# A change to a kernel

A Trainium2 kernel in raw Bass. Each change is traced through the code before it is run; then its result is given, and at the end why.

## The inputs

From the reference program:

~~~python
D_MODEL = 2048
BATCH = 1
SEQ = 256
DEPTH = 1
DEC_BATCH = 8
DEC_SEQ = 4
PAST_LEN = 1024
PAGE_SIZE = 128
HEAD_DIM = 64
D_MIX = D_MODEL
D_ATT = D_MIX // 4
D_SSD = D_MIX // 2
D_LRU = D_MIX - D_ATT - D_SSD
H_ATT = D_ATT // HEAD_DIM
H_SSD = D_SSD // HEAD_DIM
SSD_GROUPS = 2
SSD_STATE = 128
SSD_CHUNK = 128
CONV_W = 4
SSD_CONV_DIM = D_SSD + 2 * SSD_GROUPS * SSD_STATE
LRU_BLOCKS = D_LRU // HEAD_DIM
LRU_BW = D_LRU // LRU_BLOCKS
LRU_C = 8.0
D_FF = ((8 * D_MODEL // 3 + 127) // 128) * 128
Q_BLOCK = 128
RMS_EPS = 1e-6
IN_SIZES = (D_ATT, D_ATT, D_ATT, H_ATT, D_SSD, SSD_CONV_DIM, H_SSD, D_LRU, D_LRU)
N_IN = sum(IN_SIZES)
kernel_name = "hymba_fox_ssd_rglru_macaron_step"
F32 = jnp.float32
~~~

The reference program's inputs, by name, type and shape:

~~~text
x_prompt: float32 [1, 256, 2048]
x_sample: float32 [8, 4, 2048]
cache_k: float32 [1, 80, 128, 8, 64]
cache_v: float32 [1, 80, 128, 8, 64]
cache_logf: float32 [1, 80, 128, 8]
page_table: int32 [8, 8]
state_ssd: float32 [1, 8, 16, 64, 128]
state_ssd_conv: float32 [1, 8, 3, 1536]
state_lru: float32 [1, 8, 512]
state_lru_conv: float32 [1, 8, 3, 512]
ffn1_norm: float32 [1, 2048]
ffn1_w_gate: float32 [1, 2048, 5504]
ffn1_w_up: float32 [1, 2048, 5504]
ffn1_w_down: float32 [1, 5504, 2048]
mix_norm: float32 [1, 2048]
w_in: float32 [1, 2048, 5144]
fox_b_f: float32 [1, 8]
ssd_conv_w: float32 [1, 4, 1536]
ssd_conv_b: float32 [1, 1536]
ssd_dt_bias: float32 [1, 16]
ssd_a_log: float32 [1, 16]
ssd_d: float32 [1, 16]
ssd_norm: float32 [1, 1024]
lru_conv_w: float32 [1, 4, 512]
lru_conv_b: float32 [1, 512]
lru_w_a: float32 [1, 8, 64, 64]
lru_b_a: float32 [1, 512]
lru_w_x: float32 [1, 8, 64, 64]
lru_b_x: float32 [1, 512]
lru_lambda: float32 [1, 512]
w_out: float32 [1, 2048, 2048]
ffn2_norm: float32 [1, 2048]
ffn2_w_gate: float32 [1, 2048, 5504]
ffn2_w_up: float32 [1, 2048, 5504]
ffn2_w_down: float32 [1, 5504, 2048]
final_norm: float32 [2048]
~~~

## The kernel

This version passes the check below. Parts that the changes do not touch are left out, as marked.

~~~python
from contextlib import ExitStack
import numpy as np
import concourse.bass as bass
from concourse import mybir
F32 = mybir.dt.float32
F32R = mybir.dt.float32r
I32 = mybir.dt.int32
ACT = mybir.ActivationFunctionType
ALU = mybir.AluOpType
AX = mybir.AxisListType
P = 128
D = 2048
KT = D // P
NP_, ND, NT = 256, 8, 4
NS = ND * NT
N = NP_ + NS
DFF = 5504
FT = DFF // P
GROUPS = (15, 15, 13)
HG = max(GROUPS)
EPS = 1e-6
H_ATT, H_SSD, HD, ST = 8, 16, 64, 128
PAGE, PAGES = 128, 8
PAST = PAGE * PAGES
POOLP = 80
VRING = 4
SEGW = 3 * P + NS
CW = 4
HC = CW - 1
XBC, DSSD, DLRU = 1536, 1024, 512
XT_, LT_ = XBC // P, DLRU // P
LRU_C = 8.0
O_Q, O_K, O_V, O_F, O_Z = 0, 512, 1024, 1536, 1544
O_XBC, O_DT, O_G, O_U = 2568, 4104, 4120, 4632
BIG = 1.0e30
MIX = 1
IN_TILES, OUT_TILES = 41, 32
LOADS = 4
R_CW, R_CB, R_LW, R_LB, R_BA, R_BX, R_LAM, R_NRM = 0, 48, 60, 76, 80, 84, 88, 92
NPAR = 100
AT = {}
class Plan:
    def __init__(self, nc, at, end):
        self.nc, self.at, self.end = nc, at, end
    def __call__(self, name, shape, dtype=F32):
        size = 4 * int(np.prod(shape[1:]))
        t = self.nc.alloc_sbuf_tensor_at(name, list(shape), dtype, offset=self.at)
        AT[name] = self.at
        self.at += -(-size // 32) * 32
        assert self.at <= self.end, (name, self.at, self.end)
        return t
def build(nc, I, O):
    ctx = ExitStack()
    sems = {}
    def sem(name):
        if name not in sems:
            sems[name] = ctx.enter_context(nc.semaphore(name))
        return sems[name]
# ... lines 59 to 77 left out
    XAT = fixed.at
    xT = fixed("xT", [P, KT, N])
    ARENA = fixed.at
    ffn = Plan(nc, ARENA, SB1)
    h_hi = ffn("h_hi", [P, HG, N], F32R)
    h_lo = ffn("h_lo", [P, HG, N], F32R)
    sg = ffn("sg", [P, 2, N])
    hm = ffn("hm", [P, 2, N])
    fin = Plan(nc, ARENA, SB1)
    mix = Plan(nc, XAT, SB1)
    kpage = mix("kpage", [P, 4, 512])
    qblk = mix("qblk", [P, 4, 4, 32])
    vpage = mix("vpage", [P, VRING, 512])
    kts = mix("kts", [P, 2, 512])
    bias = mix("bias", [P, PAST])
    assert mix.at == AT["vpage"] + 2 * VRING * 2048
    vpages = Plan(nc, AT["vpage"], mix.at)("vpages", [P, 2 * VRING, 512])
    ps = mix("ps", [P, PAST + NS])
    att_o = ps[:, 0:512]
# ... lines 97 to 101 left out
    masks = mix("masks", [P, 2, NS])
    A1 = mix.at
    pid = mix("pid", [1, ND * PAGES], I32)
    lfo = mix("lfo", [P, 3, H_ATT])
# ... lines 106 to 109 left out
    sc48 = mix("sc48", [P, 3, N])
    nat = mix("nat", [P, 3, 144])
    nat_e = mix("nat_e", [P, 48])
    negc = mix("negc", [P, N])
# ... lines 114 to 133 left out
    LATE = mix.at
    xsT = mix("xsT", [P, 12, N])
    attT = mix("attT", [P, 4, N])
    uT = mix("uT", [P, 4, N])
    gT = mix("gT", [P, 4, N])
    pro = Plan(nc, LATE, SB1)
    xnat = pro("xnat", [P, 3, D])
    gnat = pro("gnat", [64, P])
    pnat = pro("pnat", [NPAR, P])
    early = Plan(nc, LATE, SB1)
    lfp = early("lfp", [64, PAGE, H_ATT])
    sfx = early("sfx", [64, H_ATT, PAGE + 1])
    later = early("later", [64, 64])
    hin = Plan(nc, AT["attT"], AT["gnat"])
    histn = hin("histn", [HC * ND, 16 * P])
    h0n = hin("h0n", [ND, DLRU])
    ep = Plan(nc, XAT, A1)
    lru_r = ep("lru_r", [P, 4, N])
    lru_i = ep("lru_i", [P, 4, N])
    assert ep.at <= AT["vpage"]
    ep = Plan(nc, ARENA, A1)
    xsn = ep("xsn", [P, 3, DSSD])
    bnat = ep("bnat", [P, 3, 256])
    cbm = ep("cbm", [P, 2, SEGW])
    zT = ep("zT", [P, 8, N])
    lst = ep("lst", [P, 4, 9])
    lseg = ep("lseg", [P, 2, SEGW])
    mseg = ep("mseg", [P, 2, SEGW])
    sst = ep("sst", [P, 2, 512])
    hout = Plan(nc, AT["vpage"], ARENA)("hout", [P, 2, 512])
    bexp = Plan(nc, AT["xn_hi"] + 4 * 4 * N, AT["xn_lo"])("bexp", [2 * NS, 2, ND, P])
    snew = Plan(nc, AT["sst"], A1)("snew", [P, 2, 512])
    def over(other, name, shape):
        return Plan(nc, AT[other], SB1)(name, shape)
    h0 = Plan(nc, AT["xn_lo"] + 4 * 4 * N, AT["ident"])("h0", [P, 4, 512])
    grs = over("lwa", "grs", [P, 3, 2, N])
    m_hi = Plan(nc, AT["lseg"], A1)("m_hi", [P, 8, N], F32R)
    m_lo = Plan(nc, AT["attT"], AT["gT"])("m_lo", [P, 8, N], F32R)
    h0t = over("gT", "h0t", [P, 2, 512])
    ys = over("uT", "ys", [P, 1024])
    lrs = over("lwa", "lrs", [P, 512])
    gsq = over("xsn", "gsq", [P, 2, NS])
    fin.at += 4 * KT * N
    yT = Plan(nc, AT["xn_hi"], AT["xn_lo"])("yT", [P, KT, N])
    ynat = fin("ynat", [P, 3, D])
    bank = [ctx.enter_context(nc.psum_tensor(f"bank{i}", [P, 512], F32)) for i in range(8)]
    STAT = 7
    seg, at = {}, 0
    for f in range(2):
        for g, n in enumerate(GROUPS):
            for what, m in (("up", 2 * n), ("down", KT)):
                seg[what, f, g] = at
                at += m
        if f == 0 and MIX:
            seg["in"], seg["out"] = at, at + IN_TILES
            at += IN_TILES + OUT_TILES
    FF0 = {(f, g): f * FT + sum(GROUPS[:g]) for f in range(2) for g in range(3)}
    XA0 = {(f, g): (f * 3 + g) * KT + f * MIX * OUT_TILES for f in range(2) for g in range(3)}
    XO0 = 3 * KT
    NORM = {"ffn1": (0, 0, 0), "mix": (1, XO0, 1), "ffn2": (1 + MIX, XA0[1, 0], 2), "final": (2 + MIX, XA0[1, 2] + KT, 3)}
    FN = [NORM["ffn1"][0], NORM["ffn2"][0]]
    def cols(w, k0, nk, c0, width=P):
        rows = w.rearrange("(k p) c -> p k c", p=P)
        return rows[:, k0:k0 + nk, bass.ds(c0, width)]
    def tile_ap(buf, slot, nk):
        return buf[:, slot, 0:nk * P]
    WG = [I["ffn1_w_gate"][0], I["ffn2_w_gate"][0]]
    WU = [I["ffn1_w_up"][0], I["ffn2_w_up"][0]]
    WD = [I["ffn1_w_down"][0], I["ffn2_w_down"][0]]
    IN0, OUT0 = seg["in"], seg["out"]
    T_Q, T_K, T_V, T_X, T_U, T_G, T_Z = 1, 5, 9, 13, 25, 29, 33
    IN_COL = [O_F] + [o + P * j for o, c in ((O_Q, 4), (O_K, 4), (O_V, 4), (O_XBC, 12), (O_U, 4), (O_G, 4), (O_Z, 8))
                      for j in range(c)]
    x_save = nc.dram_tensor("x_save", [P, KT, N], F32, kind="Internal").ap()
    suf_d = nc.dram_tensor("suf_d", [ND, H_ATT, PAST], F32, kind="Internal").ap()
    SC, CS, WDC = 0, 1, 2
    SR = slice(32, 48)
    SX = slice(NS, 2 * NS)
    def sampled(ap):
        return ap.rearrange("p (b t) -> p b t", t=NT)
    def strided(ap, at, *dims):
        return bass.AP(ap.tensor, ap.offset + at, [list(ap.ap[0])] + [list(d) for d in dims])
    def windows(ap, at):
        return strided(ap, at, (HC + NT, ND), (1, NT))
    STEPS = [("in", 0), ("in", 1), ("in", 2), ("gates", 0), ("in", 3), ("gates", 1), ("in", 4), ("gates", 2), ("in", 5)]
    STEPS += [("turn_gates",), ("in", 6), ("lam",), ("in", 7), ("suffix",)]
    STEPS += [("in", t) for t in range(8, T_X + 1)] + [("turn_kv",)]
    tiles = iter(range(T_X + 1, IN_TILES))
    def tile():
        return [("in", next(tiles))]
    for n in range(H_ATT + 2):
        STEPS += [("prompt", n)] + [("keys", n)] * (n < PAGES) + [("keys_end", 0)] * (n == PAGES) + [("max", 0)] * (n > PAGES) + tile()
    STEPS += [("probs", 0)]
    for n in range(PAGES):
        STEPS += [("values", n)] + [("scale", 0)] * (n == PAGES - 1) + [("keys", PAGES + n)] + tile()
    STEPS += [("merge_heads", 0), ("keys_end", 1)] + tile() + [("max", 1)] + tile() + [("probs", 1)]
    for what, pages in (("lru_gates", (8, 9)), ("lru_decay", (10,)), ("lru_scan", (11, 12)), ("lru_out", (13,))):
        STEPS += [(what,)] + [("values", n) for n in pages] + tile()
    STEPS += [("values", 14), ("values", 15), ("scale", 1)] + tile() + [("merge_heads", 1)]
    heads = iter(range(H_SSD + 2))
    def ssd(n):
        return [("ssd", next(heads)) for _ in range(n)]
    STEPS += [("turn_x", b) for b in range(3)] + [("scores",), ("hist", 0), ("hist", 1)] + tile()
    STEPS += [("hist", 2), ("hist", 3)] + ssd(2) + tile()
    STEPS += ssd(2) + [("in", IN_TILES), ("merge", 0)]
    outs = iter(range(KT))
    for n, h in enumerate(heads):
        STEPS += [("ssd", h)] + ([("out", next(outs))] if n % 2 == 0 else [])
    STEPS += [("decay_x",), ("out", next(outs)), ("state", 0), ("state", 1)]
    for u in range(2 * ND + 1):
        STEPS += [("unit", u)] + ([("out", next(outs))] if u in (2, 6, 10) else [])
        STEPS += [("gate_prompt", u // 2) if u % 2 == 0 else ("sum_prompt", u // 2)] * (u < 2 * ND)
    rest = [("out", n) for n in outs]
    STEPS += [("carry",)] + rest[0:1]
    for n in range(4):
        STEPS += [("groups", n)] + rest[1 + n:2 + n if n < 3 else None]
    JOB = {}
    for step in STEPS:
        what, i = step[0], step[-1]
        names = {"suffix": [("later",)], "turn_gates": [("nat",), ("dec",)],
                 "turn_kv": [(x, b) for b in range(3) for x in "kv"],
                 "keys": [("kt", u) for u in range(4 * i, 4 * i + 4)] if what == "keys" else [],
                 "probs": [("pt", i, q) for q in range(3)], "merge_heads": [("heads", i)],
                 "lru_gates": [(x, c) for c in range(4) for x in ("r", "i")],
                 "hist": [("hist", i)], "lru_out": [("lru_state",)],
                 "turn_x": [("x", i, 0), ("x", i, 1), ("b", i)], "scores": [("cb", 0), ("cb", 1)],
                 "state": [("state", i)], "carry": [("ys",)], "groups": [("mean",)] if i == 0 else []}.get(what, [])
        if what == "prompt":
            names = [("sc", i)] * (i < H_ATT) + [("p", i - 1)] * (1 <= i <= H_ATT) \
                + [("pv", i - 2)] * (i >= 2)
        if what == "ssd":
            names = [("acs", i)] * (i < H_SSD) + [("y", (i - 3) // 2)] * (i >= 3 and i % 2)
        if what == "unit":
            names = ([("ht", i)] if i < 2 * ND else []) + ([("up", i - 1)] if i else [])
        for name in names:
            JOB[name] = len(JOB)
    def page_of(u):
        return (u // 32 * 4 + u % 4) * PAGES + u % 32 // 4
    def key_slot(r):
        return kts[:, r, :] if r < 2 else kvn[:, r - 2, 0:512]
    def value_slot(u):
        w = u - 32
        if w < 0:
            return u % VRING, u // VRING + 1
        slot = w % (2 * VRING)
        return slot, w // (2 * VRING) + 1 + (32 // VRING if slot < VRING else 0)
    def in_bank(t):
        return bank[t % 2 if t else 4]
    def side(*name):
        return bank[5 + JOB[name] % 3]
    def claim(pe, *name):
        j = JOB[name]
        if j >= 3:
            pe.wait_ge(sem(f"side_read{j % 3}"), j // 3)
        return side(*name)
    def side_done(*name):
        return sem(f"side_done{JOB[name] % 3}")
    def side_read(*name):
        return sem(f"side_read{JOB[name] % 3}")
    def take(eng, *name):
        eng.wait_ge(side_done(*name), JOB[name] // 3 + 1)
        return side(*name)
    def copied(eng, *name):
        eng.wait_ge(side_read(*name), JOB[name] // 3 + 1)
    def h0_of(name, u):
        t = I[name] if name in I else O[name]
        return t[0, 4 * (u % 2):4 * (u % 2) + 4, u // 2 * 2:u // 2 * 2 + 2].rearrange("b e p n -> (e p) b n")
    def copies(ap, n):
        return ap.unsqueeze(1).to_broadcast([ap.shape[0], n, ap.shape[1]])
    def copied_rows(b):
        return P if b < 2 else 2 * NS
    def seg_slot(h):
        return mseg[:, h % 3, :] if h % 3 < 2 else mseg3[:]
    def spread(ap, n):
        return ap.unsqueeze(2).to_broadcast([ap.shape[0], ap.shape[1], n])
    def back(ap):
        step, n = ap.ap[-1]
        return bass.AP(ap.tensor, ap.offset + step * (n - 1), [list(d) for d in ap.ap[:-1]] + [[-step, n]])
    def rows_of(blk):
        return P if blk < 2 else NS
    def toks(blk):
        return slice(blk * P, blk * P + rows_of(blk))
    PAIRS = ((slice(0, NP_), 0, slice(0, NP_)), (slice(NP_, 3 * P), 1, slice(P, NP_)),
             (slice(3 * P, SEGW), 2, slice(NP_, N)))
    block = ctx.enter_context(nc.Block())
    @block.sync
    def _(sp):
# ... lines 321 to 323 left out
        def load(base, it4, j, src, nk):
            i = base + j + it4
            if not isinstance(i, int) or i >= LOADS:
                sp.wait_ge(sem("lo_done"), i - LOADS + 1)
            elif i == 1:
                sp.wait_ge(sem("x_loaded1"), 16)
            elif i:
                sp.wait_ge(sem(f"raw_ready{i - 1}"), 16)
            slot = (base + j) % LOADS
            sp.dma_start(tile_ap(wraw, slot, nk).rearrange("p (k c) -> p k c", k=nk), src)\
                .then_inc(sem(f"raw_ready{slot}"), 16)
        for f in range(2):
# ... lines 336 to 351 left out
            if f == 0 and MIX:
# ... lines 353 to 360 left out
                def load_out(part, it4, j):
                    slot = (OUT0 + j) % LOADS
                    sp.wait_ge(sem("lo_done"), it4 + (OUT0 + part * KT + j - LOADS + 1))
                    for a, q in enumerate(((0, 3), (1, 2))[part]):
                        sp.dma_start(wraw[:, slot, a * 512:(a + 1) * 512].rearrange("p (k c) -> p k c", k=4),
                                     wo[:, q, :, bass.ds(it4 * P + j * P, P)])\
                            .then_inc(sem(f"wo_half{slot}" if a else f"raw_ready{slot}"), 16)
                def load_mix(n):
                    if n < IN_TILES:
                        load(IN0, 0, n, cols(win, 0, KT, IN_COL[n], P), KT)
                    else:
                        n -= IN_TILES
                        load_out(n // KT, 0, n % KT)
                def load_page(buf, slot, name, u):
                    at = page_of(u)
                    page = sp.value_load(pid[0:1, at:at + 1], min_val=0, max_val=POOLP - 1)
                    sp.dma_start(buf[:, slot, :],
                                 I[name][0].rearrange("n s h d -> (n s) (h d)")[bass.ds(page * PAGE, PAGE), :])\
                        .then_inc(sem(f"{name}_loaded{slot}"), 16)
                def value_page_free(u):
                    w = u - 32
                    if 4 <= w < 8:
                        sp.wait_ge(sem("scores_read"), 2)
                    elif w >= 8:
                        sp.wait_ge(sem("vpage_used"), u - 2 * VRING + 1)
                    elif u >= VRING:
                        sp.wait_ge(sem("vpage_used"), u - VRING + 1)
                def load_h0(u):
                    sp.dma_start(h0[:, u % 4, :].rearrange("q (j n) -> q j n", j=4), h0_of("state_ssd", u))\
                        .then_inc(sem(f"h0_loaded{u % 4}"), 16)
                AHEAD = LOADS - 1
# ... lines 392 to 446 left out
        for q in range(2):
            sp.wait_ge(sem(f"hist_stored{q}"), 64)
            sp.wait_ge(sem(f"snew_stored{q}"), 16 * ND)
        sp.wait_ge(sem("lru_stored"), 16 * 2)
        sp.wait_ge(sem("state_stored"), 16 * 2)
    @block.gpsimd
    def _(pool):
# ... lines 454 to 502 left out
        def sum_square(n, k):
            pool.wait_ge(sem("squared"), n * KT + k + 1)
            if isinstance(k, int) and k == 0:
                if n:
                    pool.wait_ge(sem("stat_ready"), n)
                pool.tensor_copy(ssum[:], sq[:, 0, :]).then_inc(sem("summed"), 1)
            else:
                raise AssertionError
        def sum_rest(n, k, odd):
            pool.wait_ge(sem("squared"), n * KT + k + 1)
            pool.wait_ge(sem("summed"), n * KT + k)
            pool.tensor_tensor(ssum[:], ssum[:], sq[:, odd, :], ALU.add).then_inc(sem("summed"), 1)
        def sums(n):
            sum_square(n, 0)
            sum_rest(n, 1, 1)
            with pool.Fori(1, KT // 2) as it:
                sum_rest(n, it * 2, 0)
                sum_rest(n, it * 2 + 1, 1)
# ... lines 521 to 555 left out
        KO, VO = [O["k_prompt"][0, 0], O["k_sample"][0]], [O["v_prompt"][0, 0], O["v_sample"][0]]
        for step in STEPS:
# ... lines 558 to 588 left out
            elif what == "lru_out":
                copied(pool, "lru_state")
                pool.dma_start(O["lru_state_prompt"][0], lrs[0:1, :]).then_inc(sem("lru_stored"), 16)
                pool.dma_start(O["lru_state_sample"][0], lrs[1:1 + ND, :]).then_inc(sem("lru_stored"), 16)
            elif what == "state":
                copied(pool, "state", i)
                pool.dma_start(O["ssd_state_prompt"][0, 0, 8 * i:8 * i + 8].rearrange("(j e) p n -> (e p) j n", e=2),
                               sst[:, i, :].rearrange("q (j n) -> q j n", j=4)).then_inc(sem("state_stored"), 16)
            elif what == "ssd" and 1 <= i <= H_SSD:
                h = i - 1
# ... lines 599 to 609 left out
    def _(pe):
# ... lines 611 to 643 left out
        def stat(n):
            pe.wait_ge(sem("summed"), (n + 1) * KT)
            pe.matmul(bank[STAT][:, 0:N], ones[:], ssum[:], start=True, stop=True).then_inc(sem("stat_ready"), 1)
        def products(out, slot, k, nk, rhs_hi, rhs_lo):
            hi = whi[:, slot, k * P:(k + 1) * P]
            lo = wlo[:, slot, k * P:(k + 1) * P]
            pe.matmul(out, hi, rhs_hi, start=k == 0, stop=False)
            pe.matmul(out, lo, rhs_hi, start=False, stop=False)
            return pe.matmul(out, hi, rhs_lo, start=False, stop=k == nk - 1)
        def up_pair(f, base, it4, m, first_norm):
            for j in range(2):
                i = base + it4 + 2 * m + j
                pe.wait_ge(sem("lo_done"), i + 1)
                for k in range(KT):
                    if first_norm and j == 0:
                        pe.wait_ge(sem("xn_ready"), FN[f] * KT + k + 1)
                    last = products(bank[(base + 2 * m + j) % 4][:, 0:N], (base + j) % 2, k, KT,
                                    xn_hi[:, k, :], xn_lo[:, k, :])
                last.then_inc(sem("w_used"), 1)
                if first_norm and j == 1 - f:
                    stat(FN[f])
        def mix_tensor():
            def one_row(rows, r, n=P):
                return ident[rows, r:r + 1].to_broadcast([rows.stop - rows.start, n])
            def turn(out, src, n=P):
                return pe.transpose(out, src, ident[0:n, 0:n])
            def turn_copies(out, src, many, n=P):
                if many == 1:
                    return turn(out, src, n)
                for r in range(many):
                    m = pe.matmul(out[r * NS:(r + 1) * NS, :], src, ident[0:n, 0:n], start=True, stop=True)
                return m
            def in_tile(t):
                i = IN0 + t
                pe.wait_ge(sem("lo_done"), i + 1)
                if t >= 3:
                    pe.wait_ge(sem("in_taken"), t - 1)
                for k in range(KT):
                    if t == 0:
                        pe.wait_ge(sem("xn_ready"), KT + k + 1)
                    last = products(in_bank(t)[:, 0:N], i % 2, k, KT, xn_hi[:, k, :], xn_lo[:, k, :])
                last.then_inc(sem("w_used"), 1)
                if t == 0:
                    stat(1)
            def prompt_pv(h):
                to = claim(pe, "pv", h)[(h % 2) * HD:(h % 2 + 1) * HD, :]
                at = (h % 2) * 384
                v = slice(512 + h * HD, 512 + (h + 1) * HD)
                copied(pe, "p", h)
                pe.matmul(to[:, 0:P], kvn[:, 0, v], pts[:, at:at + P], start=True, stop=True)
                pe.matmul(to[:, P:NP_], kvn[:, 0, v], pts[:, at + P:at + NP_], start=True, stop=False)
                m = pe.matmul(to[:, P:NP_], kvn[:, 1, v], pts[:, at + NP_:at + 384], start=False, stop=True)
                m.then_inc(side_done("pv", h), 1)
# ... lines 697 to 739 left out
            for step in STEPS:
# ... lines 741 to 749 left out
                elif what == "turn_gates":
                    to = claim(pe, "nat")
                    pe.wait_ge(sem("decay_ready"), 1)
                    for b in range(3):
                        for pl in range(3):
                            src = sc48[0:48, pl, toks(b)]
                            turn_copies(to[:, b * 144 + pl * 48:b * 144 + pl * 48 + 48], src, 1 if b < 2 else 2, 48)
                    turn_copies(to[:, 432:480], e48[0:48, :], 4, 48).then_inc(side_done("nat"), 1)
                    to = claim(pe, "dec")
                    for j in range(8):
# ... lines 760 to 898 left out
                elif what == "state":
                    to = claim(pe, "state", i)
                    pe.wait_ge(sem("xw_ready"), 1)
                    for j in range(4):
                        c = 4 * i + j
                        for b in range(2):
                            m = pe.matmul(to[:, j * P:(j + 1) * P], xsn[:, b, c * P:(c + 1) * P], bnat[:, b, i * ST:(i + 1) * ST],
                                          start=b == 0, stop=b == 1)
                    m.then_inc(side_done("state", i), 1)
                elif what == "unit":
                    if i < 2 * ND:
# ... lines 910 to 914 left out
                    if i:
# ... lines 916 to 922 left out
                        for q in range(4):
                            m = pe.matmul(bank[2 + c // 4][NS * q:NS * (q + 1), c % 4 * P:(c % 4 + 1) * P],
                                          cpad[:, c // 4, b0 + q, :], h0t[:, u % 2, q * P:(q + 1) * P],
                                          start=b0 == 0, stop=b0 > 0)
                        m.then_inc(sem("h0t_used"), 1)
                elif what == "carry":
                    to = claim(pe, "ys")
# ... lines 930 to 937 left out
                        .then_inc(sem("prompt_mean"), 1)
# ... lines 939 to 1004 left out
    def _(act):
# ... lines 1006 to 1010 left out
        rows = ((R_CW, I["ssd_conv_w"][0].rearrange("w (c p) -> (w c) p", p=P)),
                (R_CB, I["ssd_conv_b"][0].rearrange("(c p) -> c p", p=P)),
                (R_LW, I["lru_conv_w"][0].rearrange("w (c p) -> (w c) p", p=P)),
                (R_LB, I["lru_conv_b"][0].rearrange("(c p) -> c p", p=P)),
                (R_BA, I["lru_b_a"][0].rearrange("(c p) -> c p", p=P)),
                (R_BX, I["lru_b_x"][0].rearrange("(c p) -> c p", p=P)),
                (R_LAM, I["lru_lambda"][0].rearrange("(c p) -> c p", p=P)),
                (R_NRM, I["ssd_norm"][0].rearrange("(c p) -> c p", p=P)))
        for r, src in rows:
            act.dma_start(pnat[r:r + src.shape[0], :], src).then_inc(sem("params_loaded"), 16)
        def square(n, k, odd, wait_pool):
            if wait_pool:
                act.wait_ge(sem("summed"), n * KT + k - 1)
            act.activation(sq[:, odd, :], xT[:, bass.ds(k, 1), :].rearrange("p o t -> p (o t)"), ACT.Square)\
                .then_inc(sem("squared"), 1)
        def hi(base, it4, j, nk):
            i = base + it4 + j
            slot = (base + j) % LOADS
            act.wait_ge(sem(f"raw_ready{slot}"), 16 * ((base + j) // LOADS + 1) + it4 * 4)
            if not isinstance(i, int) or i >= 2:
                act.wait_ge(sem("w_used"), i - 1)
            act.copy(tile_ap(whi, (base + j) % 2, nk), tile_ap(wraw, slot, nk)).then_inc(sem("hi_done"), 1)
# ... lines 1033 to 1041 left out
        def silu(ff, par):
            act.wait_ge(sem("scaled"), ff + 1)
            act.activation(sg[:, par, :], sg[:, par, :], ACT.Silu).then_inc(sem("silu_done"), 1)
        def root(n):
            act.wait_ge(sem("mean_ready"), n + 1)
            act.activation(rs[:, 1, :], rs[:, 0, :], ACT.Ln).then_inc(sem("root_step"), 1)
            act.wait_ge(sem("root_step"), 2 * n + 1)
            act.activation(rs[:, 1, :], rs[:, 1, :], ACT.Exp, scale=-0.5).then_inc(sem("root_step"), 1)
        def round_x(n, k):
            act.activation(xn_hi[:, bass.ds(k, 1), :].rearrange("p o t -> p (o t)"),
                           xT[:, bass.ds(k, 1), :].rearrange("p o t -> p (o t)"), ACT.Copy,
                           scale=gains[:, n, bass.ds(k, 1)]).then_inc(sem("xhi_ready"), 1)
        X_DONE = [0, XO0, XO0 + OUT_TILES, XA0[1, 2] + KT]
        def finish_x(n, k, odd, wait_pool):
            if wait_pool:
                act.wait_ge(sem("summed"), n * KT + k - 1)
            act.wait_ge(sem("x_added"), k + (X_DONE[n] - KT + 1))
            if n < 3:
                round_x(n, k)
            square(n, k, odd, False)
        def mix_scalar():
            def hi_mix(n):
                if n < IN_TILES:
                    hi(IN0, 0, n, KT)
                else:
                    n -= IN_TILES
                    act.wait_ge(sem(f"wo_half{(OUT0 + n) % LOADS}"), 16 * (n // 4 + 1))
                    hi(OUT0, 0, n, 8)
# ... lines 1070 to 1072 left out
            for step in STEPS:
# ... lines 1074 to 1106 left out
                elif what == "prompt":
                    if i < H_ATT:
                        act.wait_ge(sem("fox_max"), i + 1)
                        for b, c in enumerate((slice(0, P), slice(P, 384))):
                            w = ps[:, (i % 2) * 384 + c.start:(i % 2) * 384 + c.stop]
                            n = 2 * (i % 2) + b
# ... lines 1113 to 1170 left out
                elif what == "lru_out":
                    act.wait_ge(sem("in_taken"), T_Z)
                    act.activation(gT[:], gT[:], ACT.Gelu_apprx_tanh).then_inc(sem("g_ready"), 1)
                elif what == "merge":
                    act.wait_ge(sem("w_used"), IN0 + IN_TILES)
                    copied(act, "heads", 1)
                    act.copy(xn_hi[:, 0:4, :], attT[:]).then_inc(sem("m_rounded"), 1)
                    act.wait_ge(sem("lru_done"), 1)
                    act.copy(xn_hi[:, 12:16, :], gT[:]).then_inc(sem("m_rounded"), 1)
                elif what == "ssd":
                    if i < H_SSD:
                        copied(act, "acs", i)
                        w, s = lseg[:, i % 2, 0:3 * P], lseg[0:NS, i % 2, 3 * P:]
                        act.activation(w, w, ACT.Exp)
                        act.activation(s, s, ACT.Exp).then_inc(sem("lseg_exp"), 1)
                elif what == "out":
                    hi_mix(IN_TILES + i + 1)
                elif what == "state":
                    src = take(act, "state", i)
                    act.copy(sst[:, i, :], src[:, :]).then_inc(side_read("state", i), 1)
                elif what == "unit" and i < 2 * ND:
                    src = take(act, "ht", i)
                    if i >= 2:
                        act.wait_ge(sem("h0t_used"), i - 1)
                    act.copy(h0t[:, i % 2, :], src[:, :]).then_inc(side_read("ht", i), 1)
                elif what == "gate_prompt":
                    act.wait_ge(sem("gated_y"), i + 1)
                    act.activation(zT[:, i, 0:NP_], xsT[:, i, 0:NP_], ACT.Square).then_inc(sem("y_squared"), 1)
                elif what == "carry":
                    act.wait_ge(sem("gated_y"), 9)
                    act.activation(zT[:, :, NP_:N], xsT[:, 0:8, NP_:N], ACT.Square).then_inc(sem("y_squared"), 1)
                elif step == ("groups", 0):
                    copied(act, "mean")
                    act.activation(grs[:, 1], grs[:, 0], ACT.Ln).then_inc(sem("groot_step"), 1)
                    act.wait_ge(sem("groot_step"), 1)
                    act.activation(grs[:, 1], grs[:, 1], ACT.Exp, scale=-0.5).then_inc(sem("groot_step"), 1)
                elif step == ("groups", 2):
                    for q in range(2):
                        act.wait_ge(sem(f"snew_stored{q}"), 16 * ND)
# ... lines 1210 to 1272 left out
        for kg in range(4):
            for b in range(3):
                t = 3 * kg + b
                if t % 2:
                    rows = P if b < 2 else NS
                    act.wait_ge(sem("y_turned"), t + 1)
                    act.wait_ge(sem("newton"), 16)
                    act.activation(ynat[0:rows, b, kg * 512:(kg + 1) * 512], bank[t % 7][0:rows, :], ACT.Copy,
                                   scale=rs[0:rows, 2, b:b + 1]).then_inc(sem("y_ready2"), 1)
    @block.vector
    def _(dve):
# ... lines 1284 to 1306 left out
        def scale_y(k, added):
            dve.wait_ge(sem("x_added"), added)
            dve.tensor_scalar(yT[:, bass.ds(k, 1), :].rearrange("p o t -> p (o t)"),
                              xT[:, bass.ds(k, 1), :].rearrange("p o t -> p (o t)"), gains[:, 3, bass.ds(k, 1)], None,
                              ALU.mult).then_inc(sem("y_gained"), 1)
        def split_x(n, k):
            dve.wait_ge(sem("xhi_ready"), n * KT + k + 1)
            dve.scalar_tensor_tensor(out=xn_lo[:, bass.ds(k, 1), :].rearrange("p o t -> p (o t)"),
                                     in0=xT[:, bass.ds(k, 1), :].rearrange("p o t -> p (o t)"),
                                     scalar=gains[:, n, bass.ds(k, 1)],
                                     in1=xn_hi[:, bass.ds(k, 1), :].rearrange("p o t -> p (o t)").bitcast(F32),
                                     op0=ALU.mult, op1=ALU.subtract).then_inc(sem("xn_ready"), 1)
        def lo(base, it4, j, nk):
            i = base + it4 + j
            dve.wait_ge(sem("hi_done"), i + 1)
            s = (base + j) % 2
            dve.tensor_tensor(tile_ap(wlo, s, nk), tile_ap(wraw, (base + j) % LOADS, nk),
                              tile_ap(whi, s, nk).bitcast(F32), ALU.subtract).then_inc(sem("lo_done"), 1)
        def pre(i, bk, ff, par):
            dve.wait_ge(sem("w_used"), i + 1)
            if not isinstance(ff, int) or ff >= 2:
                dve.wait_ge(sem("gated"), ff - 1)
            dve.tensor_tensor(sg[:, par, :], bank[bk][:, 0:N], rs[:, 2, :], ALU.mult).then_inc(sem("scaled"), 1)
# ... lines 1330 to 1344 left out
        def add_x(i, bk, n_add, before, k, scale):
            dve.wait_ge(sem("w_used"), i + 1)
            if before is not None:
                dve.wait_ge(sem("x_added"), before)
            xk = xT[:, bass.ds(k, 1), :].rearrange("p o t -> p (o t)")
            dve.scalar_tensor_tensor(out=xk, in0=bank[bk][:, 0:N], scalar=scale, in1=xk, op0=ALU.mult,
                                     op1=ALU.add).then_inc(sem("x_added"), 1)
        class Chain:
            n = 0
            def __call__(self, instruction):
                instruction.then_inc(sem("chain"), 1)
                self.n += 1
                dve.wait_ge(sem("chain"), self.n)
        chain = Chain()
        def absolute(e, v):
            dve.scalar_tensor_tensor(out=e, in0=v, scalar=-1.0, in1=v, op0=ALU.mult, op1=ALU.max)\
                .then_inc(sem("abs_ready"), 1)
        def softplus(v, e, s, p, q, nth):
            softplus_start(e, s, p, q, nth)
            softplus_end(v, s, p, q)
        def softplus_start(e, s, p, q, nth):
            dve.wait_ge(sem("exp_ready"), nth)
            chain(dve.tensor_scalar(s, e, 2.0, None, ALU.add))
            chain(dve.reciprocal(s, s))
            chain(dve.tensor_tensor(s, s, e, ALU.mult))
            chain(dve.tensor_tensor(p, s, s, ALU.mult))
            chain(dve.tensor_scalar(q, p, 1.0 / 17, None, ALU.mult))
        def softplus_end(v, s, p, q):
            for c in range(15, 1, -2):
                chain(dve.scalar_tensor_tensor(out=q, in0=q, scalar=1.0 / c, in1=p, op0=ALU.add, op1=ALU.mult))
            chain(dve.scalar_tensor_tensor(out=q, in0=q, scalar=1.0, in1=s, op0=ALU.add, op1=ALU.mult))
            chain(dve.tensor_scalar(v, v, 0.0, None, ALU.max))
            chain(dve.scalar_tensor_tensor(out=v, in0=q, scalar=2.0, in1=v, op0=ALU.mult, op1=ALU.add))
# ... lines 1378 to 1383 left out
        def keep_histories():
            dve.wait_ge(sem("hist_turned"), 1)
            dve.tensor_copy(params[:], bank[6][:, 0:NPAR])
            dve.tensor_copy(histT[:].rearrange("p c h -> p (c h)"), bank[4][:, 0:384])
            dve.tensor_copy(h0T[:].rearrange("p c b -> p (c b)"), bank[4][:, 384:416])
            dve.tensor_copy(masks[:].rearrange("p g (b t) -> p (g b) t", t=NT),
                            bank[4][:, 416:420].unsqueeze(1).to_broadcast([P, 2 * ND, NT])).then_inc(sem("masks_step"), 1)
        def out_add(n, part):
            dve.wait_ge(sem("w_used"), OUT0 + part * KT + n + 1)
            if part:
                dve.wait_ge(sem("x_added"), XO0 + n + 1)
            elif n == 0:
                dve.wait_ge(sem("x_back"), 16)
            dve.tensor_tensor(xT[:, n, :], xT[:, n, :], bank[n % 2][:, 0:N], ALU.add).then_inc(sem("x_added"), 1)
        def mix_vector():
# ... lines 1399 to 1448 left out
            def lo_mix(n):
                if n < IN_TILES:
                    lo(IN0, 0, n, KT)
                else:
                    lo(OUT0, 0, n - IN_TILES, 8)
# ... lines 1454 to 1457 left out
            for step in STEPS:
# ... lines 1459 to 1479 left out
                elif what == "lam":
# ... lines 1481 to 1483 left out
                    chain(dve.tensor_scalar(lam[:, 0, :], lam[:, 0, :], LRU_C, None, ALU.mult))
                    dve.tensor_scalar(lam[:, 2, :], lam[:, 0, :], -1.0, None, ALU.mult).then_inc(sem("lam_ready"), 1)
                elif step == ("gates", 0):
                    dve.wait_ge(sem("in_taken"), 1)
# ... lines 1488 to 1491 left out
                elif what == "gates":
# ... lines 1493 to 1497 left out
                    dve.tensor_tensor(sampled(wd[:, NP_:N]), strided(cs, NP_ + NT - 1, (NT, ND), (0, NT)),
                                      sampled(cs[:, NP_:N]), ALU.subtract).then_inc(sem("sums_ready"), 1)
                    dve.tensor_scalar(negc[0:72, :], cs, -1.0, None, ALU.mult).then_inc(sem("negc_ready"), 1)
                    dve.wait_ge(sem("tables_ready"), 1)
                    dve.tensor_copy(cshl[SR, :], cs[SR, :]).then_inc(sem("cshl_ready"), 1)
# ... lines 1503 to 1505 left out
                elif what == "turn_gates":
# ... lines 1507 to 1511 left out
                    dve.tensor_copy(nat_e[:], src[:, 432:480])
                    dve.tensor_copy(nat[0:2 * NS, 2, :], src[0:2 * NS, 288:432]).then_inc(side_read("nat"), 1)
                    src = take(dve, "dec")
                    dve.tensor_copy(dec[:].rearrange("p j b -> p (j b)"), src[:, 0:64]).then_inc(side_read("dec"), 1)
# ... lines 1516 to 1560 left out
                elif what == "max":
# ... lines 1562 to 1565 left out
                    for c in range(2):
                        cs = slice(c * 512, (c + 1) * 512)
                        dve.tensor_tensor(ps[:, cs], bank[2 + c][:, :], bias[:, cs], ALU.add)
                    dve.tensor_tensor(ps[:, PAST:PAST + NS], bank[4][:, 0:NS], masks[:, i, :], ALU.add)\
# ... lines 1570 to 1575 left out
                elif what == "scale":
                    dve.wait_ge(sem("sample_pv"), i + 1)
                    dve.tensor_scalar(att_o, bank[4][:, :], rr[:, 0:1], None, ALU.mult).then_inc(sem("att_o_ready"), 1)
                elif what == "merge_heads":
                    src = take(dve, "heads", i)
                    for e in range(2):
                        half = slice(e * HD, (e + 1) * HD)
                        m = dve.tensor_copy(strided(attT[half], NP_ + 16 * i, (N, 4), (NT, 4), (1, NT)),
                                            strided(src[half, :], NT * e, (P + 2 * NT, 4), (32, 4), (1, NT)))
# ... lines 1585 to 1611 left out
                elif what == "lru_out":
# ... lines 1613 to 1615 left out
                    dve.wait_ge(sem("g_ready"), 1)
                    dve.tensor_tensor(gT[:], gT[:], lru_r[:], ALU.mult).then_inc(sem("lru_done"), 1)
                elif what == "turn_x":
                    n = copied_rows(i)
                    for half in range(2):
                        src = take(dve, "x", i, half)
                        dve.tensor_tensor(xsn[0:n, i, half * 512:(half + 1) * 512].rearrange("p (h c) -> p h c", c=HD),
                                          src[0:n, :].rearrange("p (h c) -> p h c", c=HD),
                                          spread(nat[0:n, i, 32 + 8 * half:40 + 8 * half], HD), ALU.mult)\
                            .then_inc(side_read("x", i, half), 1)
                    src = take(dve, "b", i)
                    dve.tensor_copy(bnat[0:n, i, :], src[0:n, 0:256]).then_inc(side_read("b", i), 1)
                elif what == "scores":
                    dve.tensor_copy(strided(cpad[:], 0, (ND * NS, 2), (NS + NT, ND), (1, NT)),
                                    strided(xsT[:, 10, :], NP_, (N, 2), (NT, ND), (1, NT)))
                    for g in range(2):
                        src = take(dve, "cb", g)
                        dve.tensor_tensor(cbm[:, g, 0:3 * P], src[:, 0:3 * P], tri[:], ALU.mult)
                        dve.tensor_tensor(cbm[0:NS, g, 3 * P:], src[0:NS, 3 * P:SEGW], tris[0:NS, :], ALU.mult)\
                            .then_inc(side_read("cb", g), 1)
                elif what == "merge":
# ... lines 1637 to 1639 left out
                    dve.wait_ge(sem("m_rounded"), 2)
                    dve.tensor_tensor(xn_lo[:, 12:16, :], gT[:], xn_hi[:, 12:16, :].bitcast(F32), ALU.subtract)\
                        .then_inc(sem("merged"), 4)
                elif what == "ssd":
                    if i < H_SSD:
                        src = take(dve, "acs", i)
                        if i >= 2:
                            dve.wait_ge(sem("mseg_ready"), i - 1)
                        for cs, kb, q in PAIRS:
                            n = rows_of(kb)
                            m = dve.tensor_scalar(lseg[0:n, i % 2, cs], src[0:n, q], nat[0:n, kb, 48 + 32 + i:48 + 33 + i], 0.0,
                                                  ALU.subtract, ALU.min)
                        m.then_inc(side_read("acs", i), 1)
                    if i >= 3 and i % 2:
                        j = (i - 3) // 2
                        src = take(dve, "y", j)
                        dve.scalar_tensor_tensor(out=xsT[:, j, :], in0=xsT[:, j, :], scalar=dcol[:, j:j + 1],
                                                 in1=src[:, 0:N], op0=ALU.mult, op1=ALU.add).then_inc(side_read("y", j), 1)
                elif what == "out":
                    if i:
                        out_add(i - 1, 0)
                    lo_mix(IN_TILES + i + 1)
                elif what == "decay_x":
                    for b, rows in ((0, slice(0, P)), (1, slice(0, P)), (2, SX)):
                        xv = xsn[rows, b, :].rearrange("p (h c) -> p h c", c=HD)
                        m = dve.tensor_tensor(xv, xv, spread(nat[rows, b, 96 + 32:96 + 48], HD), ALU.mult)
                    m.then_inc(sem("xw_ready"), 1)
                    for g in range(2):
                        dve.tensor_tensor(bexp[SX, g, :, :], copies(bnat[SX, 2, g * ST:(g + 1) * ST], ND),
                                          spread(bmask[SX, :], ST), ALU.mult).then_inc(sem("bexp_ready"), 1)
                elif what == "unit":
                    if i:
                        u = i - 1
                        src = take(dve, "up", u)
                        if u >= 2:
                            dve.wait_ge(sem(f"snew_stored{u % 2}"), 16 * (u // 2))
                        else:
                            dve.wait_ge(sem("state_stored"), 32)
                        for j in range(4):
                            cs = slice(j * P, (j + 1) * P)
                            m = dve.scalar_tensor_tensor(out=snew[:, u % 2, cs], in0=h0[:, u % 4, cs],
                                                         scalar=dec[:, u // 2, 4 * (u % 2) + j:4 * (u % 2) + j + 1],
                                                         in1=src[:, cs],
                                                         op0=ALU.mult, op1=ALU.add)
                        m.then_inc(side_read("up", u), 1)
                elif what == "carry":
                    dve.wait_ge(sem("h0t_used"), 2 * ND)
                    for g in range(2):
                        dve.tensor_tensor(ys[:, g * 512:(g + 1) * 512].rearrange("p (h c) -> p h c", c=HD),
                                          bank[2 + g][:, :].rearrange("p (h c) -> p h c", c=HD),
                                          spread(nat_e[:, 32 + 8 * g:40 + 8 * g], HD), ALU.mult).then_inc(sem("ys_ready"), 1)
                    src = take(dve, "ys")
                    dve.tensor_tensor(xsT[:, 0:8, NP_:N], xsT[:, 0:8, NP_:N],
                                      src[:, 0:8 * NS].rearrange("p (j t) -> p j t", t=NS), ALU.add)\
                        .then_inc(side_read("ys"), 1)
                    copied(dve, "ys")
                    dve.tensor_tensor(xsT[:, 0:8, NP_:N], xsT[:, 0:8, NP_:N], zT[:, :, NP_:N], ALU.mult)\
                        .then_inc(sem("gated_y"), 1)
                    dve.wait_ge(sem("y_squared"), 9)
                    dve.tensor_reduce(gsq[:], zT[:, :, NP_:N].rearrange("p (g j) t -> p g t j", g=2), AX.X, ALU.add)\
                        .then_inc(sem("gsq_ready"), 1)
                elif what == "gate_prompt":
                    if i == 0:
                        dve.wait_ge(sem("z_silu"), 2)
                    dve.tensor_tensor(xsT[:, i, 0:NP_], xsT[:, i, 0:NP_], zT[:, i, 0:NP_], ALU.mult)\
                        .then_inc(sem("gated_y"), 1)
                elif step == ("groups", 0):
                    v, y, z = (grs[:, c] for c in range(3))
                    dve.wait_ge(sem("prompt_mean"), 8)
                    dve.tensor_scalar(v[:, :, 0:NP_], bank[4][:, :].rearrange("p (g t) -> p g t", g=2), 1.0 / 512, EPS,
                                      ALU.mult, ALU.add)
                    src = take(dve, "mean")
                    dve.tensor_scalar(v[:, :, NP_:N], src[:, 0:2 * NS].rearrange("p (g t) -> p g t", g=2), 1.0 / 512, EPS,
                                      ALU.mult, ALU.add).then_inc(side_read("mean"), 1)
                elif step == ("groups", 1):
                    dve.wait_ge(sem("groot_step"), 2)
                    chain(dve.tensor_tensor(z, y, y, ALU.mult))
                    chain(dve.tensor_tensor(z, z, v, ALU.mult))
                    chain(dve.tensor_scalar(z, z, -0.5, 1.5, ALU.mult, ALU.add))
                    chain(dve.tensor_tensor(z, z, y, ALU.mult))
                elif step == ("groups", 2):
                    for g in range(2):
                        for j in range(4 * g, 4 * g + 4):
                            m = dve.scalar_tensor_tensor(out=zT[:, j, :], in0=xsT[:, j, :],
                                                         scalar=params[:, R_NRM + j:R_NRM + j + 1], in1=z[:, g, :],
                                                         op0=ALU.mult, op1=ALU.mult)
                        m.then_inc(sem("yn_done"), 1)
                elif step == ("groups", 3):
                    for g in range(2):
                        dve.wait_ge(sem("m_rounded"), g + 3)
# ... lines 1730 to 1744 left out
        for f in range(2):
# ... lines 1746 to 1751 left out
            for g, n in enumerate(GROUPS):
                base, ff0, xa0 = seg["up", f, g], FF0[f, g], XA0[f, g]
                for m in range(3):
# ... lines 1755 to 1759 left out
                    elif g:
                        add_x(i - 1, (i - 1) % 4, 0, xa0 - KT if xa0 - KT > 0 else None, KT - 1, 0.5)
                    elif f:
                        out_add(KT - 1, 1)
# ... lines 1764 to 1791 left out
                for j in range(4):
# ... lines 1793 to 1795 left out
                    else:
                        add_x(base + j - 1, (base + j - 1) % 4, 0, xa0 - KT + j if g or f else None, j - 1, 0.5)
                        if g == 2:
                            if f:
# ... lines 1800 to 1824 left out
_OUTS = {
# ... lines 1826 to 1833 left out
_INS = ["x_prompt", "x_sample", "cache_k", "cache_v", "cache_logf", "page_table", "state_ssd", "state_ssd_conv",
# ... lines 1835 to 1838 left out
def kernel(**inputs):
    import concourse.bacc as _bacc
    from concourse.bass_utils import run_bass_kernel_spmd as _run
    nc = _bacc.Bacc("TRN2", target_bir_lowering=False, num_devices=1, dynamic_dma_scratch_size=4096)
    arrays = {k: np.ascontiguousarray(inputs[k]) for k in _INS}
    I = {k: nc.dram_tensor(k, a.shape, mybir.dt.from_np(a.dtype), kind="ExternalInput").ap() for k, a in arrays.items()}
    O = {k: nc.dram_tensor("out_" + k, shape, F32, kind="ExternalOutput").ap() for k, shape in _OUTS.items()}
    build(nc, I, O)
    r = _run(nc, [arrays], core_ids=[0])
    return tuple(r.results[0]["out_" + k] for k in _OUTS)
~~~

## The check

Each version is built for the chip and then run in the instruction-level simulator with its race detector on. The run must end, and the outputs must be finite and agree with the reference within bounds. A version can fail by a data race, a semaphore race, a deadlock, NaN or inf, wrong values, a read of memory that it has not written, or a refusal by the build. The simulator fills memory that was never written with NaN and refuses most reads of bytes that still belong to an earlier tile. The race detector takes semaphore waits and drains, with what follows from them, as order. Queue order serves between TensorE's matmuls and transposes, except in the row-tile case below; on another engine it does not order a compute instruction's write after an earlier compute instruction's read, whatever the distance. It also counts as data races, when nothing orders them, two engines on one PSUM bank and 32-partition quadrant, reads included; two matmuls from different row tiles of one tiling mode into one bank and quadrant; and two Pool instructions in which different Q7 cores both read or both write the same 16 partitions, the cores being counted from each operand's start partition. A wait on an engine's compute instruction covers its earlier compute instructions. Most reads of SBUF or PSUM bytes last written under another tensor's name are refused, padding included.

## Change 1, to the kernel above

~~~diff
--- before.py
+++ after.py
@@ -159,10 +159,9 @@
     lst = ep("lst", [P, 4, 9])
     lseg = ep("lseg", [P, 2, SEGW])
     mseg = ep("mseg", [P, 2, SEGW])
-    sst = ep("sst", [P, 2, 512])
+    snew = ep("snew", [P, 2, 512])
     hout = Plan(nc, AT["vpage"], ARENA)("hout", [P, 2, 512])
     bexp = Plan(nc, AT["xn_hi"] + 4 * 4 * N, AT["xn_lo"])("bexp", [2 * NS, 2, ND, P])
-    snew = Plan(nc, AT["sst"], A1)("snew", [P, 2, 512])
     def over(other, name, shape):
         return Plan(nc, AT[other], SB1)(name, shape)
     h0 = Plan(nc, AT["xn_lo"] + 4 * 4 * N, AT["ident"])("h0", [P, 4, 512])
@@ -170,6 +169,7 @@
     m_hi = Plan(nc, AT["lseg"], A1)("m_hi", [P, 8, N], F32R)
     m_lo = Plan(nc, AT["attT"], AT["gT"])("m_lo", [P, 8, N], F32R)
     h0t = over("gT", "h0t", [P, 2, 512])
+    sst = over("gT", "sst", [P, 2, 512])
     ys = over("uT", "ys", [P, 1024])
     lrs = over("lwa", "lrs", [P, 512])
     gsq = over("xsn", "gsq", [P, 2, NS])
@@ -237,16 +237,18 @@
     STEPS += [("hist", 2), ("hist", 3)] + ssd(2) + tile()
     STEPS += ssd(2) + [("in", IN_TILES), ("merge", 0)]
     outs = iter(range(KT))
+    units = iter(range(2 * ND + 1))
+    def out(n=1):
+        return [("out", next(outs)) for _ in range(n)]
+    STEPS += [("decay_s",)]
     for n, h in enumerate(heads):
-        STEPS += [("ssd", h)] + ([("out", next(outs))] if n % 2 == 0 else [])
-    STEPS += [("decay_x",), ("out", next(outs)), ("state", 0), ("state", 1)]
-    for u in range(2 * ND + 1):
-        STEPS += [("unit", u)] + ([("out", next(outs))] if u in (2, 6, 10) else [])
-        STEPS += [("gate_prompt", u // 2) if u % 2 == 0 else ("sum_prompt", u // 2)] * (u < 2 * ND)
-    rest = [("out", n) for n in outs]
-    STEPS += [("carry",)] + rest[0:1]
-    for n in range(4):
-        STEPS += [("groups", n)] + rest[1 + n:2 + n if n < 3 else None]
+        j, odd = h // 2 - 2, h % 2
+        STEPS += [("ssd", h), ("unit", next(units)), ("sum_prompt" if odd else "gate_prompt", j)]
+        STEPS += out() if n % 3 != 2 else []
+    for u, more in zip(units, ([("gate_prompt", 7)], [("sum_prompt", 7)] + out(), [])):
+        STEPS += [("unit", u)] + more
+    STEPS += [("carry",)] + out() + [("groups", 0), ("decay_x",)] + out() + [("groups", 1)] + out() + [("groups", 2)] + out()
+    STEPS += [("state", 0), ("state", 1), ("groups", 3)] + out()
     JOB = {}
     for step in STEPS:
         what, i = step[0], step[-1]
@@ -1187,6 +1189,7 @@
                     hi_mix(IN_TILES + i + 1)
                 elif what == "state":
                     src = take(act, "state", i)
+                    act.wait_ge(sem("h0t_used"), 2 * ND)
                     act.copy(sst[:, i, :], src[:, :]).then_inc(side_read("state", i), 1)
                 elif what == "unit" and i < 2 * ND:
                     src = take(act, "ht", i)
@@ -1660,10 +1663,13 @@
                         out_add(i - 1, 0)
                     lo_mix(IN_TILES + i + 1)
                 elif what == "decay_x":
-                    for b, rows in ((0, slice(0, P)), (1, slice(0, P)), (2, SX)):
-                        xv = xsn[rows, b, :].rearrange("p (h c) -> p h c", c=HD)
-                        m = dve.tensor_tensor(xv, xv, spread(nat[rows, b, 96 + 32:96 + 48], HD), ALU.mult)
+                    for b in range(2):
+                        xv = xsn[:, b, :].rearrange("p (h c) -> p h c", c=HD)
+                        m = dve.tensor_tensor(xv, xv, spread(nat[:, b, 96 + 32:96 + 48], HD), ALU.mult)
                     m.then_inc(sem("xw_ready"), 1)
+                elif what == "decay_s":
+                    xv = xsn[SX, 2, :].rearrange("p (h c) -> p h c", c=HD)
+                    dve.tensor_tensor(xv, xv, spread(nat[SX, 2, 96 + 32:96 + 48], HD), ALU.mult)
                     for g in range(2):
                         dve.tensor_tensor(bexp[SX, g, :, :], copies(bnat[SX, 2, g * ST:(g + 1) * ST], ND),
                                           spread(bmask[SX, :], ST), ALU.mult).then_inc(sem("bexp_ready"), 1)
@@ -1673,8 +1679,6 @@
                         src = take(dve, "up", u)
                         if u >= 2:
                             dve.wait_ge(sem(f"snew_stored{u % 2}"), 16 * (u // 2))
-                        else:
-                            dve.wait_ge(sem("state_stored"), 32)
                         for j in range(4):
                             cs = slice(j * P, (j + 1) * P)
                             m = dve.scalar_tensor_tensor(out=snew[:, u % 2, cs], in0=h0[:, u % 4, cs],
~~~

### Trace

1. The diff in order.
 - Hunk 1: `snew` takes the place of `sst` at the end of the `ep` plan, and the alias `snew` at `AT["sst"]` goes.
 - Hunk 2: `sst` [P,2,512] is now laid over `gT`, at the same start as `h0t`.
 - Hunk 3: `STEPS` is reordered. `decay_s` comes first, and units and gate/sum steps run among the `ssd` heads. `decay_x` moves behind `carry` and `("groups", 0)`, and `state` moves behind `("groups", 2)`.
 - Hunk 4: ACT waits `h0t_used` >= 16 before writing `sst`.
 - Hunk 5: `decay_x` keeps row blocks 0 and 1 and `xw_ready`. `decay_s` takes rows SX of block 2 and the `bexp` writes.
 - Hunk 6: DVE loses `state_stored` >= 32 before the first `snew` writes.

2. Space. `snew` and the old `sst` both take 2*512*4 = 4096 bytes, so the `ep` plan keeps its end. `gT` is 4*288*4 = 4608 bytes and holds the 4096-byte `sst`. `m_hi` starts at `lseg` with 8*288*4 = 9216 bytes. `lseg` and `mseg` are 3328 each, so `m_hi` covers 2560 bytes of `snew`. ACT waits `snew_stored0/1` >= 128 in `("groups", 2)`, which guards that overlap.

3. Step counts. Four heads come before the loop (`ssd(2)` twice), so `heads` yields 4 to 17, 14 trips.
 - h=4: j=0, even, giving unit 0, `gate_prompt` 0 and out 0.
 - h=5: j=0, odd, giving unit 1, `sum_prompt` 0 and out 1.
 - h=10: j=3, unit 6, `gate_prompt` 3.
 - h=17: j=6, unit 13, `sum_prompt` 6.
 - Units 14, 15 and 16 follow with `gate_prompt` 7 and `sum_prompt` 7.
 - `out` runs for n%3 != 2, which is 10 times. One more follows in the zip, four behind carry, groups 0, groups 1 and groups 2, and one at the end: 16 = KT. `outs` is exactly used up.

4. Does `gate_prompt` j come after head output j? The `ssd` branch writes `xsT[:, j, :]` at odd i, j=(i-3)//2. Output 0 comes at i=3, before h=4; output 1 at i=5, before h=6; output 7 at i=17, before `gate_prompt` 7. For j=1, call `("acs",5)` job b: `("y",1)` is b+1, `("ht",1)` b+2, `("up",0)` b+3, `("acs",6)` b+4. PE's claim of b+4 waits for the read of b+1, and DVE takes `("acs",6)` before `gate_prompt` 1. That chain orders DVE's read after its own write.

5. For j=0 the same chain is missing: `("y",0)` is a+1, `("acs",4)` is a+2, and only a+4 waits on a+1. One remaining link is `dve.wait_ge(sem("z_silu"), 2)`. The silu needs the last `in` tile, taken in step `("in", IN_TILES)`, which stands after `("ssd", 3)` on DVE. The increments of `in_taken` and `z_silu` are in left-out lines, so this is plausible order rather than proven order, and no fault is shown.

6. `bexp` early. It starts 4608 bytes into `xn_hi` and takes 2*8*128*4 = 8192 bytes, ending at 12800; slots 12:16 start at 13824 and slots 0:4 end at 4608. The `merge` results there are untouched. The last `in` tile read the middle slots. ACT waits `w_used` for it before `m_rounded`, and DVE waits `m_rounded` >= 2 in `merge`, ahead of `decay_s`. PE waiting on `bexp_ready` also covers the earlier `xsn[SX, 2]` write. Whether `ssd_y` reads only rows 0:32 of block 2 is left out.

7. `h0t` over `gT`, now written at unit 0 soon after `merge`. DVE reads `gT` in `merge` for `xn_lo[:, 12:16, :]`. ACT passes `copied(act, "acs", 4)` in `("ssd", 4)` before unit 0, and that increment comes from a DVE instruction after the merge read. Ordered.

8. The dropped `state_stored` wait protected `sst` bytes under `snew`. `snew` no longer shares with `sst`; later slots keep `snew_stored{u%2}` >= 16*(u//2): u=2 waits 16, u=15 waits 112. `sst` against `h0t`: `h0t_used` reaches 16 when PE has consumed all 16 units, and ACT waits for 16. Both aliases are guarded there. What reuses the `gT` bytes after `state` lies partly in left-out lines.

9. `decay_x` moved behind `carry`: does anything overwrite `xsn` before it? The plan line `gsq = over("xsn", "gsq", [P, 2, NS])` is unchanged. It puts `gsq` at the start of `xsn`: 2*32*4 = 256 bytes per partition, all 128 partitions. In `xsn` [P,3,1024] those bytes are `xsn[:, 0, 0:64]`, head 0 of block 0.

10. DVE's order in the new `STEPS`: `("carry",)`, out, `("groups", 0)`, `("decay_x",)`. In `carry` DVE executes `dve.tensor_reduce(gsq[:], zT[:, :, NP_:N]..., AX.X, ALU.add)`, filling all 64 words. Then `decay_x` runs with b=0: `xv = xsn[:, b, :]...` and `dve.tensor_tensor(xv, xv, spread(nat...), ALU.mult)`. Its input includes words 0:64, last written under the name `gsq`. No `turn_x` step lies between, and `turn_x` is the writer of `xsn`'s values. Formerly `decay_x` and `state` both preceded `carry`, so the alias was dead by then.

11. Could it count as a race instead? PE's `mean` product waits for the squares sum through `gsq_ready` (its lines are left out). DVE's `take(dve, "mean")` in `("groups", 0)` follows `("mean",)` on PE, so the reduce and PE's use should be finished before `decay_x` overwrites them. The write of `gsq` itself against older PE reads of `xsn[:, 0, 0:64]` (head 0's y) is covered, since DVE took `("y", 0)` long before. The access is ordered, but its contents belong to another tensor. Had it been allowed, `state` 0 would use squares for head 0's x, giving a wrong `ssd_state_prompt`.

12. Does a hang come first? PE's `state` waits `xw_ready` 1 from `decay_x`, which stands earlier on DVE. ACT's `h0t_used` wait is met by units already passed. Sync's `load_h0` schedule is left out, and no printed line shows a cycle.

13. Weighing. The read of `gsq`'s bytes through `xsn` in `decay_x` is certain on every schedule, because both instructions sit in DVE's fixed program. The order for j=0 and the reuse of the `gT` bytes are only open points in left-out lines. The forecast is a refused read of bytes that now belong to `gsq`.

Verdict before the run: it reads memory that it has not written, or goes out of bounds (chance of passing: 4 in 100).

### Result

The version failed with a data race.

~~~text
RaceCondition: Single-core race (core 0)
WRITE(grs_139) without proper synchronization with prior op READ(lrs_145) that updates lru_stored to 16, but this WRITE only waited on lru_stored >= 0. The prior op is SDMA packets on SWDGE queue 0 (qPoolDynamic) engines 0,1,2,3,4,5,6,7,8,9,10,11,12,13,14,15 (#99 on engine 0).
Prior Instruction I-4220 :  PL DMACopy wait:S[side_read1]>=38 out=[dt.float32@out_lru_state_prompt_set:[[32, 16], [1, 1], [1, 32]]] in=[dt.float32@lrs_145_set:[[512, 1], [32, 16], [1, 32]]] queue=qPoolDynamic mode=Copy oob_is_err=True cce_op=AluOpType.bypass single_packet=False ant_dge_precooked=False  update:S[lru_stored]+=16
Current Instruction I-17923 : DVE TensorScalarPtr wait:S[prompt_mean]>=8 out=[dt.float32@grs_139_set:[[1728, 128], [288, 2], [1, 256]]] in=[dt.float32@bank4_set:[[512, 128], [1, 512]], 0.001953125, 0.000001] op0=AluOpType.mult reverse0=False op1=AluOpType.add reverse1=False apply_transpose=False is_tensor_scalar_addr=False is_scalar_tensor_tensor=False is_tensor_tensor_scan=False negate_second_output=False 
~~~

## Trying a fix

The message names the DVE write of `grs` in `("groups", 0)` and the Pool queue's DMA that reads `lrs` for `lru_state_prompt`. Both tensors start at `AT["lwa"]`. The `side_read1` >= 38 in the message is the DMA's own wait; the DVE write waits only for `prompt_mean` >= 8, and no order gives it any count of `lru_stored`. Formerly `unit` 1 waited `state_stored` >= 32. The state DMAs followed the two `lrs` DMAs on Pool's queue, so their increments also covered those earlier reads. Hunk 6 removed that wait as if it guarded only `sst`. The repair here waits for both stores, 2 * 16 = 32, just before the first `grs` write; restoring `state_stored` at `unit` 1 would deadlock the new order. Steps 9 and 10 also found a second fault, `gsq` over block 0 of `xsn`. Block 2 is free by `carry`, and `state` reads only blocks 0 and 1, so `gsq` moves there.

~~~diff
--- before.py
+++ after.py
@@ -173,5 +173,5 @@
     ys = over("uT", "ys", [P, 1024])
     lrs = over("lwa", "lrs", [P, 512])
-    gsq = over("xsn", "gsq", [P, 2, NS])
+    gsq = Plan(nc, AT["xsn"] + 2 * 4 * DSSD, AT["bnat"])("gsq", [P, 2, NS])
     fin.at += 4 * KT * N
     yT = Plan(nc, AT["xn_hi"], AT["xn_lo"])("yT", [P, KT, N])
@@ -1711,4 +1711,5 @@
                     v, y, z = (grs[:, c] for c in range(3))
                     dve.wait_ge(sem("prompt_mean"), 8)
+                    dve.wait_ge(sem("lru_stored"), 16 * 2)
                     dve.tensor_scalar(v[:, :, 0:NP_], bank[4][:, :].rearrange("p (g t) -> p g t", g=2), 1.0 / 512, EPS,
                                       ALU.mult, ALU.add)
~~~

The wait counts both `lrs` stores, issued long before, so it adds order without a cycle. `gsq` takes 256 bytes at offset 8192 of `xsn`, below `bnat`; DVE has taken the last head output and the last `up` before writing it, so PE's reads of block 2 are over. Open risks are other order that `state_stored` carried, and whether `grs` reaches `nat`, since the plan lines around `lwa` are left out. Chance of passing: 77 in 100.

The patched version passed the check.

The run confirms the two hunks together, though not on a chip. The wait for both stores cures the race and adds only order that the `grs` write needs; it could also stand earlier on DVE, as in `carry`. The `gsq` move takes away the read under the wrong name, which no run reached or tested alone. That PE's reads of block 2 of `xsn` are over rests partly on left-out lines. No part of the change is given up.

## Why change 1 failed

A write over a DMA's source needs that read to be finished. Within one queue of one engine, a later packet's write comes after an earlier packet's read. By the Trainium skill's DMA page, all 16 engines post a Pool DMA's increments, so the full count of the later `state` stores stood for the `lrs` reads.

On a chip the overlap is unordered, but the DMA is issued much earlier; harm is possible, likely rare, not run.

The trace in hindsight. Step 8 went wrong. It said the dropped `state_stored` wait "protected `sst` bytes under `snew`" and closed once those bytes were separate. It assumed the wait served only its own buffer. Listing what else that wait ordered would have shown the two `lru_stored` DMAs issued earlier on Pool, and a search of the printed lines for `lru_stored` shows only one wait, the final one on `sp`. No step visited `grs` or `lrs`. Step 12 looked only for a hang, and step 13 called the open points left-out lines although this one was printed.

Steps 9 and 10 named a second fault that the code supports: `gsq` was written over `xsn` before `decay_x` read it. The patched version does not have it, since `gsq` now lies in block 2 of `xsn`, which `decay_x` and `state` leave alone. It would come later than the race, because `("groups", 0)` precedes `("decay_x",)`; its outcome alone is not run. The step counts, the byte sums and the `out` total of 16 recount correctly.

To carry over. When a change deletes a wait on a DMA's completion, list every earlier DMA on that queue whose source reads the wait also covered, and check each later writer that overlays those source bytes.
